# A change to a kernel

A Trainium2 kernel in raw Bass. Each change is traced through the code before it is run; then its result is given, and at the end why.

## The inputs

From the reference program:

~~~python
D_MODEL = 1024
BATCH = 1
SEQ = 512
DEPTH = 2
HEAD_DIM = 64
H_A = D_MODEL // HEAD_DIM
KV_A = 4
G_A = H_A // KV_A
WINDOW_A = 128
BLOCK_A = 128
H_B = D_MODEL // HEAD_DIM
DILATED_GROUPS = ((128, 1), (512, 4), (2048, 16))
N_GROUPS_B = len(DILATED_GROUPS)
BLOCK_B = 64
D_FF = -(-8 * D_MODEL // (3 * 256)) * 256
RMS_EPS = 1e-6
NEG = -1e30
DEPTH_2 = 1
CTX_LEN = 256
GRID_W = 64
H_M = 8
D_HM = 64
W_M = H_M * D_HM
H_R = 8
D_HR = 64
W_R = H_R * D_HR
MIX_W = W_M + W_R
W_LORA = 64
A_LORA = 64
G_LORA = 128
CONV_K = 3
CONV_CH = 2 * W_M + 3 * W_R
SECTION_WIDTHS = (W_M, W_M, W_R, W_R, W_R, W_M, W_M, 4 * H_M, W_LORA, W_LORA, A_LORA, G_LORA)
IN_COLS = sum(SECTION_WIDTHS)
SPLIT_POINTS = tuple(int(v) for v in np.cumsum(SECTION_WIDTHS)[:-1])
CHUNK = 64
N_GROUPS = 4
E_PER_GROUP = 8
N_EXPERTS = N_GROUPS * E_PER_GROUP
TOP_K_IN_GROUP = 2
D_EXPERT = 512
MOE_BLOCK = 256
ALPHA = (2.0 * DEPTH_2) ** 0.25
BETA = (8.0 * DEPTH_2) ** -0.25
DECAY_SCALE = math.exp(-0.5)
def setup_inputs(seed=0):
    out = dict(first_inputs(seed))
    for name, value in second_inputs(seed + 1).items():
        if name != "x":
            out[name + "_2"] = value
    return out
def setup_inputs(seed=0):
    import zlib
    import numpy as np
    out = dict(_drawn_inputs(seed))
    spreads = {}
    factors = {'norm_mix': 3.337,
     'sink_a': 21.344,
     'ctx_2': 3.955,
     'c_ctx_2': 3.542,
     'm_bias_i_2': 14.157,
     'm_bias_f_2': 2.698,
     'm_norm_w_2': 4.641,
     'r_kk_2': 138.409,
     'r_ka_2': 3.158,
     'r_norm_w_2': 4.119,
     'r_norm_b_2': 19.394,
     'ln2_b_2': 2.823,
     'rt_g_b_2': 19.681,
     'rt_e_b_2': 14.563}
    for name, (base, spread) in spreads.items():
        noise = np.random.default_rng([zlib.crc32(name.encode()), seed]).standard_normal(out[name].shape)
        drawn = base * np.exp(spread * noise) if base else spread * noise
        out[name] = jnp.asarray(drawn.astype(out[name].dtype))
    for name, factor in factors.items():
        out[name] = (out[name] * factor).astype(out[name].dtype)
    return out
~~~

## The kernel

This version passes the check below. Parts that the changes do not touch are left out, as marked.

~~~python
from contextlib import ExitStack
import numpy as np
import concourse.bass as bass
from concourse import mybir
F32 = mybir.dt.float32
F32R = mybir.dt.float32r
U32 = mybir.dt.uint32
ALU = mybir.AluOpType
ACT = mybir.ActivationFunctionType
AX = mybir.AxisListType
P = 128
D = 1024
DC = D // P
T = 512
TT = T // P
DH = 64
# ... lines 17 to 35 left out
        self.at, self.split, self.whole_units = 0, 0, 0
# ... lines 37 to 85 left out
def over(eng, count, step, body, least=2):
# ... lines 87 to 94 left out
    pe.matmul(dst, a[0], b[0], start=start, stop=False)
    pe.matmul(dst, a[0], b[1], start=False, stop=False)
    return pe.matmul(dst, a[1], b[0], start=False, stop=stop)
# ... lines 98 to 108 left out
    def __init__(self, ctx, nc, c, x, h, gain, name, columns=0, fresh=False):
        self.c, self.x, self.h, self.gain, self.columns, self.fresh = c, x, h, gain, columns, fresh
# ... lines 111 to 186 left out
        def sb(n, shape, dt=F32):
            return ctx.enter_context(nc.sbuf_tensor(f"{name}_{n}", shape, dt))
# ... lines 189 to 195 left out
        sq = Squares(c, x, squares_of, (squares, added_up))
        gate_done, silu_ready, whole_ready, hidden_hi_ready, hidden_ready, down_done, added = normed.use(rest)
        bank = c.bank
# ... lines 199 to 313 left out
        self.c, self.src, self.parts, self.rows, self.scale, self.shift, self.kept = c, src, parts, rows, scale, shift, kept
# ... lines 315 to 358 left out
    def place(self, act):
        for k in range(DC):
            act.wait_ge(self.scaled, k + 1)
            act.activation(self.src[:, k, :], self.src[:, k, :], ACT.Identity, bias=self.shift(k), scale=self.scale(k)).then_inc(self.placed, 1)
            if k >= 1:
                self.high(act, k - 1)
        self.high(act, DC - 1)
# ... lines 366 to 373 left out
        sq = Squares(c, x, ctx.enter_context(nc.sbuf_tensor(f"{name}_squares", [P, 2, T], F32)), (squared, added_up))
        bank = c.bank
# ... lines 376 to 455 left out
    bank = c.bank
# ... lines 457 to 548 left out
        def sb(n, shape):
            return ctx.enter_context(nc.sbuf_tensor(f"ada_{n}", shape, F32))
# ... lines 551 to 553 left out
        self.spread, self.pick, self.rows = sb("spread", [P, DC, ADA_WIDE]), sb("pick", [P, ADA_WIDE]), sb("rows", [P, self.n_out * P])
# ... lines 555 to 574 left out
        rows = self.rows[:, :].rearrange("p (m q i) -> p q m i", q=ADA_TILES, i=ADA_WIDE)
# ... lines 576 to 594 left out
def attention_stage(nc, c, w, items, name, sink, project=None, modulation=None):
# ... lines 596 to 601 left out
    with ExitStack() as ctx:
        def sb(n, shape):
            return ctx.enter_context(nc.sbuf_tensor(f"{name}_{n}", shape, F32))
# ... lines 605 to 616 left out
        per = project.chunks if project else 0
# ... lines 618 to 634 left out
        def chunks_after(i):
            if not project or i >= N:
                return []
            pair, j = i // in_pair + 1, i % in_pair
# ... lines 639 to 643 left out
        with nc.Block() as block:
# ... lines 645 to 662 left out
            def _(pe):
                def pair_chunk(pair, j, ks=range(DC)):
                    n = pair * per + j
                    if ks[0] == 0:
                        before = n - 1 if n < per else n
# ... lines 668 to 677 left out
                def transposes(i, half):
                    n = 2 * i + half
                    pe.wait_ge(prob_scaled, n + 1)
                    before = n - 2 if DEEP == 2 or i >= N - in_pair + 1 or len(PT(i, half)) == 2 else n - 1
# ... lines 682 to 823 left out
def attention_a_items(q, k_, v, dist, o):
    items = []
    for m in range(DC):
        heads = [m // 4 * 8 + m % 4 + 4 * half for half in range(2)]
        kvs = [m // 4 * 2 + half for half in range(2)]
        rows = [slice(half * DH, (half + 1) * DH) for half in range(2)]
        for b in range(TT):
            first, last = max(0, b - 1), min(TT, b + 2)
# ... lines 832 to 842 left out
        rows = [slice(half * DH, (half + 1) * DH) for half in range(2)]
# ... lines 844 to 855 left out
class ProjectB:
# ... lines 857 to 861 left out
    def copy(self, eng, w, pair, j, done, copied):
        n = pair * self.chunks + j
        if n % 2 == 0:
            eng.wait_ge(done, n // 2 + 1)
        else:
            eng.wait_ge(w.used, w.at + n // 2 + 1)
        src, dst, rstd = self.bank_of(pair, j), self.qk[pair % 2][:, j, :], self.c.rstd[:, :]
        if j != 1:
            src, rstd = (v.rearrange("p (i r) -> p r i", r=4) for v in (src, rstd))
            dst = dst.rearrange("p (r i) -> p r i", r=4)
        if j % 2 == 0:
            eng.scalar_tensor_tensor(out=dst, in0=src, scalar=self.scale[:, pair:pair + 1], in1=rstd, op0=ALU.mult, op1=ALU.mult).then_inc(copied, 1)
        else:
            eng.tensor_tensor(dst, src, rstd, ALU.mult).then_inc(copied, 1)
# ... lines 876 to 948 left out
NH = 8
# ... lines 950 to 974 left out
        self.z, self.sq = room[:, 0:DC, :], room[:, DC:DC + 2, :]
# ... lines 976 to 982 left out
        for to, of in self.loads:
# ... lines 984 to 1048 left out
    def step(ins, wait=True):
# ... lines 1050 to 1056 left out
class Gates:
# ... lines 1058 to 1063 left out
        g.bm, g.rows = self.b, (self.low, self.reset, self.m)
    def use(self, semaphores):
        (self.dve_step, self.neg_ready, self.exp_ready, self.ln_ready, self.pre_ready, self.post_ready, self.turned, self.cleared) = semaphores
    def vector(self, dve):
# ... lines 1068 to 1072 left out
        step = chain_of(dve, self.dve_step)
# ... lines 1074 to 1083 left out
        for side, rev in ((slice(0, 32), False), (slice(32, GR), True)):
# ... lines 1085 to 1096 left out
        for d in range(2):
            side = slice(SIDE[d], SIDE[d] + 8)
# ... lines 1099 to 1123 left out
def project_in_stage(nc, c, w, h, u, pads, entry, gates, constants):
# ... lines 1125 to 1146 left out
    with nc.Block() as block:
# ... lines 1148 to 1163 left out
        def _(pe):
            entry.tensor(pe)
            for n, (kind, m) in enumerate(items):
# ... lines 1167 to 1171 left out
                first = P // 2 if kind == "lf" else 0
                wide = P // 2 if kind in ("la", "li", "lf") else P
# ... lines 1174 to 1195 left out
        def _(act):
# ... lines 1197 to 1204 left out
            for n, (kind, m) in enumerate(items):
# ... lines 1206 to 1224 left out
                elif kind in ("li", "lf"):
                    dst, b = (u.li, u.bias[0:64, 0:1]) if kind == "li" else (u.lf, u.bias[0:64, 1:2])
# ... lines 1227 to 1237 left out
        def _(dve):
            entry.vector(dve)
            for m in range(CONV_CHUNKS):
# ... lines 1241 to 1245 left out
                def weight(dy, dx):
                    col = COLS["conv"] + (3 * dy + dx) * CONV_CHUNKS + m
# ... lines 1248 to 1303 left out
def mlstm_stage(nc, c, u, g, hsum):
    with ExitStack() as ctx:
        def sb(n, shape):
            return ctx.enter_context(nc.sbuf_tensor(f"ml_{n}", shape, F32))
# ... lines 1308 to 1322 left out
        with nc.Block() as block:
# ... lines 1324 to 1393 left out
            def _(dve):
# ... lines 1395 to 1420 left out
                for n, (d, p, t) in enumerate(steps):
# ... lines 1422 to 1437 left out
                    if t >= 2:
                        for q in range(2):
# ... lines 1440 to 1454 left out
                            hs = hsum[:, t - 2, :].rearrange("p (m a e) -> p a m e", a=2, e=DH)[:, q, :, :]
# ... lines 1456 to 1465 left out
LEVELS = 7
def rwkv_prepare_stage(nc, c, u, r, f, rates_of, mask_loads):
    N = 2 * MC
    RB = 2
    with ExitStack() as ctx:
        def sb(n, shape):
            return ctx.enter_context(nc.sbuf_tensor(f"rp_{n}", shape, F32))
# ... lines 1473 to 1482 left out
        sq = early[:, 0:2 * TA].rearrange("p (i t) -> p i t", t=TA)
# ... lines 1484 to 1494 left out
        col = lambda name, m: c.cols[:, COLS[name] + m:COLS[name] + m + 1]
# ... lines 1496 to 1505 left out
        with nc.Block() as block:
            @block.sync
            def _(sp):
# ... lines 1509 to 1511 left out
                for i, (m, d) in enumerate(order):
                    sp.wait_ge(m_done, i + 1)
                    first = ORDER[d][0]
# ... lines 1515 to 1682 left out
            def _(dve):
# ... lines 1684 to 1716 left out
                dve.tensor_copy(heads.rearrange("p m (a q) -> p (m a) q", a=2), c.ident[:, 0:P:16].unsqueeze(2).broadcast_to([P, 2 * MC, DH])).then_inc(heads_ready, 1)
                dve.wait_ge(square_summed, MC)
                dve.tensor_scalar(rn[:, :], c.wide[3][:, 0:TA], 1e-24, None, ALU.max).then_inc(safe_ready, 1)
# ... lines 1720 to 1751 left out
def rwkv_stage(nc, c, r, f, masks, hsum, mixed, mo, room):
    with ExitStack() as ctx:
        def sb(n, shape, dt=F32):
            return ctx.enter_context(nc.sbuf_tensor(f"rw_{n}", shape, dt))
        both = range(2)
        G = [nc.alloc_sbuf_tensor_at("rw_G0", [P, 2, NH, 4 * P], F32, offset=room.ring_at), sb("G1", [P, 2, NH, 4 * P])]
        F = [nc.alloc_sbuf_tensor_at("rw_F0", [P, 2, MC, 4, P], F32, offset=room.x_at), sb("F1", [P, 2, MC, 4, P])]
        X, XT = [sb(f"X{d}", [P, 2, NH, DH]) for d in both], [sb(f"XT{d}", [P, 2, NH, DH]) for d in both]
        full = [sb(f"full{d}", [P, NH, P]) for d in both]
        Q = [sb(f"Q{d}", [P, NH, DH]) for d in both]
        tm = [sb(f"tm{d}", [P, 2, DM]) for d in both]
# ... lines 1763 to 1769 stand in the diff
        fresh = c.semaphores("rw", [f"{n}{d}" for n in names for d in both] + ["norm_step", "var_ready", "root_ready", "normed", "turned", "mixed",
                                                                               "x_taken"])
        loaded = fresh[0:2], fresh[2:4]
        (au_done, filled, x_started, pair_done, pair_masked, xt_started, q_done, q_ready, xx_done, x_ready, diagonal_ready, cleared,
         tm_done, tm_copied, base_done, base_ready, u_done, u_ready, y_done, y_added, gain_done, s2_ready,
         s_ready, baseT_done, baseT_ready) = [fresh[n:n + 2] for n in range(4, 2 * len(names), 2)]
        norm_step, var_ready, root_ready, normed, turned, mixed_ready, x_taken = fresh[2 * len(names):]
        QB, XB, XTB = c.bank[0], c.bank[1], c.bank[2:4]
        side = [c.bank[4:6], c.bank[6:8]]
        half = [slice(0, DH), slice(DH, P)]
        LAST = LEVELS - 1
        def tile(p, d):
# ... lines 1782 to 1787 stand in the diff
            return slice(4 * g, 4 * g + 4)
        def earlier_x(p, k, d, g):
            return SLOTS * ((LAST - 1) * p + k - 1) + 2 * g + d
        def source(d):
            return d
        def by_four(bank, at):
            return bank[:, at:at + 4 * DH].rearrange("p (h t) -> p h t", h=4)
        with nc.Block() as block:
            @block.sync
            def _(sp):
                for p in range(TAT):
                    for d in both:
# ... lines 1800 to 1806 left out
                        sp.dma_start(F[d][:, p % 2, :, :, :], f.scratch[d, tile(p, d)]).then_inc(loaded[p % 2][d], 16)
            @block.gpsimd
            def _(pool):
                def fill(p, d):
                    if p >= 2:
                        pool.wait_ge(xx_done[d], step_no(p - 2, LAST, 1) + 1)
                        pool.wait_ge(diagonal_ready[d], 4 * (p - 1))
                    for y in (X, XT):
                        pool.tensor_copy(y[d][:, p % 2, :, :], masks.ident[:, :].unsqueeze(1).broadcast_to([P, NH, DH])).then_inc(filled[d], 1)
                def diagonal(p, d, g):
                    pool.wait_ge(x_ready[d], step_no(p, LAST - 1, g) + 1)
                    if p >= 1:
                        pool.wait_ge(u_done[d], p)
                    for b in both:
                        pool.tensor_copy(full[d][half[b], group(g), half[b]], XT[d][half[b], p % 2, group(g), :]).then_inc(diagonal_ready[d], 1)
# ... lines 1822 to 1837 left out
            def _(pe):
                def starts(p, d):
                    pe.wait_ge(loaded[p % 2][d], 16 * (p // 2 + 1))
                    if p >= 2:
                        pe.wait_ge(s_ready[d], p)
                    elif p == 1:
                        pe.wait_ge(mixed_ready, MC)
# ... lines 1845 to 1851 stand in the diff
                    if m == 0:
                        pe.wait_ge(x_started[d], 2 * (p + 1))
                    else:
                        pe.wait_ge(pair_masked[d], p * NH + 2 * m)
# ... lines 1856 to 1870 stand in the diff
                        pe.wait_ge(pair_masked[d], p * NH + 4 * g + 4)
                    else:
# ... lines 1873 to 1889 stand in the diff
                        pe.wait_ge(xt_started[d], 4 * p + 2 * g + 2)
                    if n >= 1:
# ... lines 1892 to 1909 stand in the diff
                        for m in range(MC):
                            mm = pe.transpose(side[d][a][:, m * P:(m + 1) * P], F[d][:, p % 2, m, 2 + a, :], c.ident[:, :])
                        mm.then_inc(tm_done[d], 1)
                def chain(p, d, part):
                    t = tile(p, d)
                    pairs_of_heads = [(m, [(a, half[a], slice((2 * m + a) * DH, (2 * m + a + 1) * DH)) for a in both]) for m in range(MC)]
                    if part == 0:
                        if p < TAT - 1:
                            pe.wait_ge(tm_copied[d], 2 * (p + 1))
                        else:
                            pe.wait_ge(pair_masked[d], TAT * NH)
                        pe.wait_ge(s_ready[d], p + 1)
                        for m, heads in pairs_of_heads:
                            ts = slice(m * P, (m + 1) * P)
                            def state(first):
                                for a, rows, hs in heads:
                                    mm = pe.matmul(side[d][0][rows, ts], S[d][rows, m, :], F[d][rows, p % 2, m, 0, :], start=first, stop=not first)
# ... lines 1927 to 1933 stand in the diff
                                values(False)
                            else:
                                values(True)
                                mm = state(False)
# ... lines 1938 to 1943 left out
                    elif part == 2:
                        pe.wait_ge(base_ready[d], p + 1)
                        pe.wait_ge(x_ready[d], step_no(p, LAST, 1) + 1)
# ... lines 1947 to 1954 left out
                    else:
                        pe.wait_ge(u_ready[d], 2 * p + 2)
                        if t >= 2:
                            for m, heads in pairs_of_heads:
                                ts = slice(m * P, (m + 1) * P)
                                def state(first):
                                    for a, rows, hs in heads:
                                        mm = pe.matmul(side[d][0][rows, ts], S[d][rows, m, :], F[d][rows, p % 2, m, 1, :], start=first, stop=not first)
# ... lines 1963 to 1971 stand in the diff
                                    state(True)
                                    mm = corrected(False)
                                else:
                                    corrected(True)
# ... lines 1976 to 1985 left out
                def turn_hidden():
                    pe.wait_ge(normed, TT)
                    for m in range(MC):
                        for t in range(TT):
                            mm = pe.transpose(side[m // 2][m % 2][:, t * P:(t + 1) * P], hsum[:, t, m * P:(m + 1) * P], c.ident[:, :])
# ... lines 1991 to 1993 left out
                for m in range(MC):
                    for d in both:
                        pairs(0, d, m)
                for p in range(TAT):
# ... lines 1998 to 2010 stand in the diff
                                    turn(p - 1, at)
                                elif at in (2, 3):
                                    chain(p - 1, at - 2, 0)
                                elif at in (4, 5):
# ... lines 2015 to 2031 left out
            def _(dve):
                for d in both:
                    dve.memset(S[d][:, :, :], 0.0).then_inc(s_ready[d], 1)
                    dve.memset(full[d][half[1 - source(d)], :, half[source(d)]], 0.0).then_inc(cleared[d], 1)
                def start_x(p, d):
                    dve.wait_ge(au_done[d], p + 1)
                    dve.wait_ge(filled[d], 2 * p + 2)
                    for a in both:
                        dve.copy_predicated(X[d][:, p % 2, a:NH:2, :], masks.level[:, d, 0, :].unsqueeze(1).broadcast_to([P, MC, DH]),
                                            by_four(side[d][a], 0)).then_inc(x_started[d], 1)
# ... lines 2042 to 2055 stand in the diff
                        dve.copy_predicated(X[d][:, p % 2, group(g), :], masks.level[:, d, k, :].unsqueeze(1).broadcast_to([P, 4, DH]),
                                            by_four(XB, 0)).then_inc(x_taken, 1)
                        dve.copy_predicated(XT[d][:, p % 2, group(g), :], masks.level[:, 1 - d, k, :].unsqueeze(1).broadcast_to([P, 4, DH]),
                                            by_four(XTB[d], 0)).then_inc(x_ready[d], 1)
                    else:
                        a = source(d)
                        if p >= 1:
                            dve.wait_ge(u_done[d], p)
                        dve.tensor_copy(full[d][half[a], group(g), half[1 - a]], by_four(XTB[d], 0)[half[a]]).then_inc(x_ready[d], 1)
                def finish(p, d):
# ... lines 2066 to 2076 left out
                    if p < TAT - 1:
                        dve.tensor_tensor(S2[d][:, :, :], S[d][:, :, :], by_four(side[d][1], 0), ALU.add).then_inc(s2_ready[d], 1)
# ... lines 2079 to 2084 left out
                def center_hidden(t):
# ... lines 2086 to 2091 left out
                    dve.tensor_scalar(st[:, t, 1, :], st[:, t, 1, :], 1.0 / DH, LN_EPS, ALU.mult, ALU.add).then_inc(var_ready, 1)
                def scale_hidden(t):
# ... lines 2094 to 2096 left out
                    dve.tensor_tensor(x, x, st[:, t, 3, :].unsqueeze(2).broadcast_to([P, NH, DH]), ALU.mult).then_inc(normed, 1)
# ... lines 2098 to 2132 left out
                grow(TAT - 1, LAST, 1, 1)
# ... lines 2134 to 2136 left out
            def _(act):
                def carry_q(p, k, d, g):
                    n = step_no(p, k, g)
                    act.wait_ge(q_done[d], n + 1)
                    if n >= 2:
                        act.wait_ge(xx_done[d], n - 1)
                    rows = slice(0, P) if k < LAST else half[1 - source(d)]
                    act.copy(Q[d][rows, group(g), :], by_four(QB, 0)[rows]).then_inc(q_ready[d], 1)
                def carry_turned(p, d):
                    for a in both:
                        act.wait_ge(tm_done[d], 2 * p + a + 1)
                        act.copy(tm[d][:, a, :], side[d][a]).then_inc(tm_copied[d], 1)
                def carry(p, d, part):
                    if part == 0:
                        act.wait_ge(baseT_done[d], p + 1)
                        act.copy(baseT[d], side[d][0].rearrange("p (m t) -> p m t", t=P)).then_inc(baseT_ready[d], 1)
                    elif part == 1:
                        act.wait_ge(base_done[d], p + 1)
                        act.copy(base[d][:, :, :], side[d][1].rearrange("p (h e) -> p h e", e=DH)).then_inc(base_ready[d], 1)
                    else:
                        act.wait_ge(u_done[d], p + 1)
                        for a in both:
                            act.copy(U[d][:, group(a), :], by_four(side[d][a], 0)).then_inc(u_ready[d], 1)
                for p in range(TAT):
                    for k in range(1, LEVELS):
                        for s in range(SLOTS):
# ... lines 2163 to 2173 left out
                            elif at in (3, 5, 7, 9):
                                t = at // 2 - 1
                                act.wait_ge(var_ready, t + 1)
                                act.activation(st[:, t, 2, :], st[:, t, 1, :], ACT.Sqrt).then_inc(root_ready, 1)
# ... lines 2178 to 2180 left out
class HeadNorm:
    NAMES = ("hn_heads_ready", "hn_summed", "hn_centered", "hn_squared", "hn_square_summed", "hn_var_ready", "hn_root_ready", "hn_rstd_ready",
             "hn_gain_ready", "hn_spread", "hn_shift_ready", "hn_scaled", "hn_gained", "hn_mixed_ready", "x_back")
    def __init__(self, ctx, nc, c, mixed, g, bonus):
        self.c, self.g, self.bonus = c, g, bonus
        self.y = [mixed[:, MC + m, :] for m in range(MC)]
        self.sq, self.gain = (ctx.enter_context(nc.sbuf_tensor(f"hn_{n}", [P, MC, T], F32)) for n in ("sq", "gain"))
        self.rstd = ctx.enter_context(nc.sbuf_tensor("hn_rstd", [P, T], F32))
# ... lines 2189 to 2194 left out
    def col(self, name, m):
        return self.c.cols[:, COLS[name] + m:COLS[name] + m + 1]
# ... lines 2197 to 2255 left out
        self.step = chain_of(dve, self.norm_step)
# ... lines 2257 to 2270 left out
def route_stage(nc, c, w, o, x, kept, g, bonus, rows, hT, consts, loads, route, tokens):
    NR = E_GROUPS + EXPERTS
    rt, rt_bias, iota, earlier, pairs = consts
    with ExitStack() as ctx:
        def sb(n, shape, dt=F32):
            return ctx.enter_context(nc.sbuf_tensor(f"rt_{n}", shape, dt))
# ... lines 2277 to 2279 left out
        eg, sums, group = sb("eg", [P, TT, E_GROUPS]), sb("sums", [P, TT, 8]), sb("group", [P, TT])
# ... lines 2281 to 2296 left out
        before, total = counts[:, 0:TT * EXPERTS], counts[:, TT * EXPERTS:]
# ... lines 2298 to 2520 left out
def experts_stage(nc, c, w, route, tokens, pair_rows, rows_of, rows_loaded):
    ALL = U_EXPERT * EXPERTS
    base = w.at
    with ExitStack() as ctx:
        def sb(n, shape, dt=F32):
            return ctx.enter_context(nc.sbuf_tensor(f"ex_{n}", shape, dt))
        w_hi, w_lo = [sb(f"w_hi{i}", [P, UNIT], F32R) for i in range(RING)], [sb(f"w_lo{i}", [P, UNIT], F32R) for i in range(RING)]
        rows, results = route.tokens, sb("results", [P, 2, D])
# ... lines 2529 to 2538 left out
        GATE, UP, DOWN, XT, HT = c.bank[0], c.bank[1], c.bank[2:4], c.wide[2], c.bank[6]
# ... lines 2540 to 2735 left out
        def sb(n, shape):
            return ctx.enter_context(nc.sbuf_tensor(f"tail_{n}", shape, F32))
        both, x = sb("both", [P, TT, 2, D]), route.normed
# ... lines 2739 to 2783 left out
class Bag:
    pass
def second_block(nc, c, w, a, x, mod, mod1, mod_rows, ctx_parts, out, upto, dump):
    with ExitStack() as block_ctx:
        def sb(n, shape, dt=F32):
            return block_ctx.enter_context(nc.sbuf_tensor(n, shape, dt))
        c.same = sb("same", [P, P])
# ... lines 2791 to 2797 left out
        def at(part, which=0, plus=False):
            return lambda k: (mod1 if plus else mod)[:, part * DC + k, which:which + 1]
        with ExitStack() as mixer_ctx:
            def sm(n, shape, dt=F32):
                return mixer_ctx.enter_context(nc.sbuf_tensor(n, shape, dt))
# ... lines 2803 to 2816 left out
            with ExitStack() as in_ctx:
                def si(n, shape, dt=F32):
                    return in_ctx.enter_context(nc.sbuf_tensor(n, shape, dt))
# ... lines 2820 to 2822 left out
                with ExitStack() as m_ctx:
                    def smm(n, shape, dt=F32):
                        return m_ctx.enter_context(nc.sbuf_tensor(n, shape, dt))
# ... lines 2826 to 2830 left out
                    with ExitStack() as p_ctx:
                        def sp_(n, shape, dt=F32):
                            return p_ctx.enter_context(nc.sbuf_tensor(n, shape, dt))
# ... lines 2834 to 2854 left out
                    g.sc = nc.alloc_sbuf_tensor_at("ml_sc", [P, 4, 4, P], F32, offset=c.ring_at)
                    g.hout = raw[:, 2 * DM:3 * DM].rearrange("p (i e t) -> p i e t", i=2, t=DH)
                    g.qi, g.decay = view(4096, 2 * MC, T).rearrange("p (d m) t -> p d m t", d=2), smm("decay", [P, 2, MC, TAT])
                    g.ktm = view(8192, TAT, DM)
                    g.kw, g.expo = view(2048, 2, DM), view(3072, 8, P).rearrange("p (i e) t -> p i e t", i=2)
                    gates_stage(nc, c, u, g, [(r.lowrank[:, :, :], a["lowrank"])])
# ... lines 2861 to 2870 stand in the diff
                rwkv_prepare_stage(nc, c, u, r, f, a["rates"], masks.loads)
            with ExitStack() as r_ctx:
                rwkv_stage(nc, c, r, f, masks, hsum, mixed, u.mo, c)
            if upto == 8:
# ... lines 2875 to 2877 left out
            hT, rows = late[:, 8192:8192 + 2 * D].rearrange("p (i k t) -> p i k t", i=2, t=P), Bag()
# ... lines 2879 to 2884 left out
        rows, rows_loaded = Bag(), nc.alloc_semaphore("tail_rows_loaded")
        rows.gate, rows.scale, rows.shift = [sb(f"tail_row_{n}", [P, D])[:, :] for n in ("g2", "ln2_g", "ln2_b")]
# ... lines 2887 to 2892 left out
COLS = {}
def columns(names):
    at = 0
    for n, wide in names:
# ... lines 2897 to 2903 left out
def first_block(nc, c, w, a, x, mod, mod1, mod_rows, ctx_parts, upto, dump):
    with ExitStack() as first:
        h = tuple(first.enter_context(nc.sbuf_tensor(n, [P, DC, T], F32R)) for n in ("h_hi", "h_lo"))
        w.hi = [first.enter_context(nc.sbuf_tensor(f"unit_hi{i}", [P, UNIT], F32R)) for i in range(2)]
        c.rstd, c.squares = (first.enter_context(nc.sbuf_tensor(n, [P, T], F32)) for n in ("rstd", "squares"))
        c.rstd_columns = first.enter_context(nc.sbuf_tensor("rstd_columns", [P, 2, TT], F32))
        with ExitStack() as layer:
            def sl(n, shape):
                return layer.enter_context(nc.sbuf_tensor(n, shape, F32))
            q, k_, v, o = sl("q_a", [P, DC, T]), sl("k_a", [P, 2, T]), sl("v_a", [P, TT, 2 * P]), sl("o_a", [P, DC, T])
            dist, sink, scale = sl("dist_a", [P, 3 * P]), sl("sink", [P, HEADS]), sl("q_scale_a", [P, DC])
            cond, ada_b, ctx_in = sl("cond", [P, DC, 2]), sl("ada_b", [P, 6 * DC]), sl("ctx_in", [P, DC, CTX])
            project_a_stage(nc, c, w, h, x, a["x"], a["ident"], COLS["norm_mix0"], q, k_, v, (scale[:, :], a["q_scale_a"]),
                            [(dist[:, :], a["dist_a"]), (sink[:, :], a["sink"].partition_broadcast(P)), (cond[:, :, :], a["cond"]),
                             (ada_b[:, :], a["ada_b"]), (ctx_in[:, :, :], a["ctx"])])
            with ExitStack() as m_ctx:
                modulation = Modulation(m_ctx, nc, c, w, cond[:, :, :], ada_b[:, :], mod, mod1)
                attention_stage(nc, c, w, attention_a_items(q, k_, v, dist, o), "att_a", sink, modulation=modulation)
            parts = [layer.enter_context(nc.sbuf_tensor(f"ctx_{n}", [P, DC, CTX], F32R)) for n in ("hi", "lo")]
            context = ContextNorm(c, ctx_in, parts, layer.enter_context(nc.sbuf_tensor("ctx_rows", [P, 3, CTX], F32)),
                                  lambda k: mod1[:, DC + k, 1:2], lambda k: mod[:, k, 1:2], ctx_parts)
            out_stage(nc, c, w, o, h, x, "out_a", context=context)
        if upto == 1:
            return dump(x)
        rows = [(mod_rows[n].rearrange("(k p) -> p k", p=P), source[:, part * DC:(part + 1) * DC, 0])
                for n, source, part in ((GATE1, mod, 2), (SHIFT2, mod, 3), (SCALE2, mod1, 4), (GATE2, mod, 5))]
        ffn_stage(nc, c, w, h, x, COLS["norm_ffn0"], "ffn0", rows=rows)
        if upto == 2:
            return dump(x)
        with ExitStack() as layer:
            def sl(n, shape, dt=F32):
                return layer.enter_context(nc.sbuf_tensor(n, shape, dt))
            v = sl("v_b", [P, 3, TT, D])
            kept, o = nc.dram_tensor("x_kept", [P, DC, T], F32, kind="Internal").ap(), x
            qk = [sl(f"qk{i}", [P, 6, T]) for i in range(2)]
            dist, scale = sl("dist_b", [P, TT, T + 2 * P], mybir.dt.bfloat16), sl("q_scale_b", [P, DC])
            values_b_stage(nc, c, w, h, x, COLS["norm_mix1"], v,
                           (dist[:, :, :], a["dist_b"]), [(scale[:, :], a["q_scale_b"]), (kept, x[:, :, :])])
            attention_stage(nc, c, w, attention_b_items(qk, v, dist, o), "att_b", None, ProjectB(c, h, qk, scale))
            out_stage(nc, c, w, o, h, x, "out_b", kept=kept)
        if upto == 3:
            return dump(x)
        ffn_stage(nc, c, w, h, x, COLS["norm_ffn1"], "ffn1", COLS["norm_final"], ahead=0)
        if upto == 4:
            return dump(x)
        return True
def program(nc, a, out, upto=99, dump=None):
    with ExitStack() as ctx:
        def sb(n, shape, dt=F32):
            return ctx.enter_context(nc.sbuf_tensor(n, shape, dt))
# ... lines 2954 to 2960 left out
        c.wide = [ctx.enter_context(nc.psum_tensor(f"wide{i}", [P, 1024], F32)) for i in range(4)]
        c.bank = [c.wide[i // 2][:, i % 2 * 512:(i % 2 + 1) * 512] for i in range(8)]
# ... lines 2963 to 2982 left out
        mod_rows = nc.dram_tensor("mod_rows", [4, D], F32, kind="Internal").ap()
        ctx_parts = [nc.dram_tensor(n, [P, DC, CTX], F32, kind="Internal").ap() for n in ("normed_ctx_hi", "normed_ctx_lo")]
# ... lines 2985 to 3013 left out
        for half in range(2):
# ... lines 3015 to 3023 left out
    at = np.cumsum([0, DM, DM, DM, DM, DM, DM, DM, 4 * NH, 64, 64, 64, P])
# ... lines 3025 to 3049 left out
def query_scales():
    heads_a = [[m // 4 * 8 + m % 4 + 4 * half for half in range(2)] for m in range(DC)]
    heads_b = [[2 * m + half for half in range(2)] for m in range(DC)]
    return [np.repeat(np.array([[DH ** -0.5 / -slopes()[h] for h in hs] for hs in heads], np.float32).T, DH, 0) for heads in (heads_a, heads_b)]
def mixer_constants():
    pair = np.zeros((P, 8, P), np.float32)
    for d in range(2):
        for h in range(NH):
            pair[SIDE[d] + h, d * MC + h // 2, h % 2 * DH:h % 2 * DH + DH] = 1
    i = np.arange(P)
    same = (i[:, None] // DH == i[None, :] // DH).astype(np.float32)
# ... lines 3061 to 3067 stand in the diff
    since = [np.concatenate([u_.astype(np.float32) - u_[:, mid:mid + 1], u_[:, mid:mid + 1], whole], 1) for u_, mid in zip(upto, (DH - 1, DH))]
    level = np.zeros((P, 2, LEVELS - 1, P), np.uint32)
    for k in range(LEVELS - 1):
        in_block = i[:, None] >> (k + 1) == i[None, :] >> (k + 1)
        high, low = i[:, None] >> k & 1, i[None, :] >> k & 1
        level[:, 0, k, :] = in_block & (high == 1) & (low == 0)
        level[:, 1, k, :] = in_block & (high == 0) & (low == 1)
# ... lines 3075 to 3085 left out
    of = lambda name: i[name + "_2"][0].reshape(-1)
# ... lines 3087 to 3129 left out
~~~

## The check

Each version is built for the chip and then run in the instruction-level simulator with its race detector on. The run must end, and the outputs must be finite and agree with the reference within bounds. A version can fail by a data race, a semaphore race, a deadlock, NaN or inf, wrong values, a read of memory that it has not written, or a refusal by the build. The simulator fills memory that was never written with NaN and refuses most reads of bytes that still belong to an earlier tile.

## Change 1, to the kernel above

~~~diff
--- before.py
+++ after.py
@@ -1763,7 +1763,8 @@
         base, U = [sb(f"base{d}", [P, NH, DH]) for d in both], [sb(f"U{d}", [P, NH, DH]) for d in both]
         baseT = [base[d][:, :, :].rearrange("p h e -> p (h e)").rearrange("p (m t) -> p m t", t=P) for d in both]
         S, S2 = [sb(f"S{d}", [P, MC, DH]) for d in both], [sb(f"S2{d}", [P, MC, DH]) for d in both]
-        sq, st = base[0][:, :, :].rearrange("p h e -> p (h e)"), sb("st", [P, TT, 4, NH])
+        sq = base[0][:, :, :].rearrange("p h e -> p (h e)")
+        st = U[0][:, 0:2, :].rearrange("p i (t h) -> p (i t h)", h=NH).rearrange("p (t n h) -> p t n h", t=TT, n=4)
         names = ("loaded0", "loaded1", "au_done", "filled", "x_started", "pair_done", "pair_masked", "xt_started", "q_done", "q_ready",
                  "xx_done", "x_ready", "diagonal_ready", "cleared", "tm_done", "tm_copied", "base_done", "base_ready", "u_done",
                  "u_ready", "y_done", "y_added", "gain_done", "s2_ready", "s_ready", "baseT_done", "baseT_ready")
@@ -1782,6 +1783,16 @@
             return ORDER[d][p]
         def place(h):
             return h % 2 * 4 + h // 2
+        def crossed(h):
+            return h % 4 != 3
+        def home(h, b):
+            return half[1 - b] if crossed(h) else half[b]
+        def col(h, i, wide=1):
+            at = (i if crossed(h) else (i - 1) % 4) * P
+            return slice(at, at + wide * P)
+        def first_block(h, b):
+            at = col(h, 0).start + b * DH
+            return slice(at, at + DH)
         def step_no(p, k, g):
             return 2 * (LAST * p + k - 1) + g
         def group(g):
@@ -1845,7 +1856,7 @@
                     for h in range(NH):
                         rows, m = half[h % 2], h // 2
                         for b in both:
-                            mm = pe.matmul(side[d][h % 2][half[1 - b], m * DH:(m + 1) * DH], F[d][rows, p % 2, m, 0, half[b]],
+                            mm = pe.matmul(side[d][h % 2][home(h, b), m * DH:(m + 1) * DH], F[d][rows, p % 2, m, 0, half[b]],
                                            F[d][rows, p % 2, m, 2, half[b]], start=True, stop=True)
                     mm.then_inc(au_done[d], 1)
                 def pairs(p, d, m):
@@ -1856,15 +1867,15 @@
                     for h in (2 * m, 2 * m + 1):
                         rows = half[h % 2]
                         for b in both:
-                            pe.matmul(side[d][h % 2][half[1 - b], 0:P], F[d][rows, p % 2, m, 2, half[b]], F[d][rows, p % 2, m, 0, :], start=True, stop=True)
+                            pe.matmul(side[d][h % 2][home(h, b), col(h, 0)], F[d][rows, p % 2, m, 2, half[b]], F[d][rows, p % 2, m, 0, :], start=True, stop=True)
                     for h in (2 * m, 2 * m + 1):
                         rows = half[h % 2]
-                        pe.matmul(side[d][h % 2][:, P:2 * P], F[d][rows, p % 2, m, 2, :], F[d][rows, p % 2, m, 1, :], start=True, stop=True)
+                        pe.matmul(side[d][h % 2][:, col(h, 1)], F[d][rows, p % 2, m, 2, :], F[d][rows, p % 2, m, 1, :], start=True, stop=True)
                     for h in (2 * m, 2 * m + 1):
                         rows = half[h % 2]
                         ar = F[d][rows, p % 2, m, 0:2, :].rearrange("p a t -> p (a t)")
-                        pe.matmul(side[d][h % 2][:, 2 * P:4 * P], F[d][rows, p % 2, m, 3, :], ar, start=True, stop=True).then_inc(pair_done[d], 1)
-                def q_step(p, k, d, g):
+                        pe.matmul(side[d][h % 2][:, col(h, 2, 2)], F[d][rows, p % 2, m, 3, :], ar, start=True, stop=True).then_inc(pair_done[d], 1)
+                def q_waits(p, k, d, g):
                     n = step_no(p, k, g)
                     if k == 1:
                         pe.wait_ge(x_started[d], 2 * (p + 1))
@@ -1873,17 +1884,17 @@
                         pe.wait_ge(x_ready[d], step_no(p, k - 1, g) + 1)
                     if n + d >= 1:
                         pe.wait_ge(q_ready[1 - d], n + d)
-                    for e in range(4):
-                        h = 4 * g + e
-                        dst = QB[:, e * DH:(e + 1) * DH]
-                        if k < LAST:
-                            for b in both:
-                                mm = pe.matmul(dst[half[b]], G[d][half[1 - b], p % 2, h, half[b]], X[d][half[1 - b], p % 2, h, :], start=True, stop=True)
-                        else:
-                            a = source(d)
-                            mm = pe.matmul(dst[half[1 - a]], G[d][half[1 - a], p % 2, h, half[1 - a]], X[d][half[1 - a], p % 2, h, :], start=True, stop=True)
-                    mm.then_inc(q_done[d], 1)
-                def xx_step(p, k, d, g):
+                def q(p, k, d, g, e):
+                    h = 4 * g + e
+                    dst = QB[:, e * DH:(e + 1) * DH]
+                    if k < LAST:
+                        for b in both:
+                            mm = pe.matmul(dst[half[b]], G[d][home(h, b), p % 2, h, first_block(h, b)], X[d][home(h, b), p % 2, h, :], start=True, stop=True)
+                    else:
+                        a = source(d)
+                        mm = pe.matmul(dst[half[1 - a]], G[d][home(h, a), p % 2, h, first_block(h, 1 - a)], X[d][home(h, a), p % 2, h, :], start=True, stop=True)
+                    return mm
+                def xx_waits(p, k, d, g):
                     n = step_no(p, k, g)
                     pe.wait_ge(q_ready[d], n + 1)
                     if k == 1:
@@ -1892,18 +1903,53 @@
                         pe.wait_ge(x_ready[d], n)
                     if k < LAST and earlier_x(p, k, d, g) >= 1:
                         pe.wait_ge(x_taken, earlier_x(p, k, d, g))
+                def xt(p, k, d, g, e):
+                    h = 4 * g + e
+                    dst = XTB[d][:, e * DH:(e + 1) * DH]
+                    if k < LAST:
+                        for b in both:
+                            mm = pe.matmul(dst[half[b]], Q[d][half[b], h, :], XT[d][half[b], p % 2, h, :], start=True, stop=True)
+                    else:
+                        a = source(d)
+                        mm = pe.matmul(dst[half[a]], Q[d][half[1 - a], h, :], XT[d][half[1 - a], p % 2, h, :], start=True, stop=True)
+                    return mm
+                def x(p, k, d, g, e):
+                    h = 4 * g + e
+                    dst = XB[:, e * DH:(e + 1) * DH]
+                    for b in both:
+                        mm = pe.matmul(dst[home(h, b)], XT[d][half[b], p % 2, h, :], Q[d][half[b], h, :], start=True, stop=True)
+                    return mm
+                def q_step(*step):
+                    q_waits(*step)
                     for e in range(4):
-                        h = 4 * g + e
-                        x, xt = XB[:, e * DH:(e + 1) * DH], XTB[d][:, e * DH:(e + 1) * DH]
-                        if k < LAST:
-                            for b in both:
-                                pe.matmul(xt[half[b]], Q[d][half[b], h, :], XT[d][half[b], p % 2, h, :], start=True, stop=True)
-                            for b in both:
-                                mm = pe.matmul(x[half[1 - b]], XT[d][half[b], p % 2, h, :], Q[d][half[b], h, :], start=True, stop=True)
-                        else:
-                            a = source(d)
-                            mm = pe.matmul(xt[half[a]], Q[d][half[1 - a], h, :], XT[d][half[1 - a], p % 2, h, :], start=True, stop=True)
-                    mm.then_inc(xx_done[d], 1)
+                        mm = q(*step, e)
+                    mm.then_inc(q_done[step[2]], 1)
+                def xx_step(*step):
+                    xx_waits(*step)
+                    for e in range(4):
+                        mm = xt(*step, e)
+                        if step[1] < LAST:
+                            mm = x(*step, e)
+                    mm.then_inc(xx_done[step[2]], 1)
+                def q_and_xx(step, before):
+                    if step[1] == LAST or before[1] == LAST:
+                        q_step(*step)
+                        xx_step(*before)
+                        return
+                    q_waits(*step)
+                    q(*step, 0)
+                    q(*step, 3)
+                    xx_waits(*before)
+                    xt(*before, 0)
+                    x(*before, 0)
+                    q(*step, 1)
+                    xt(*before, 3)
+                    xt(*before, 1)
+                    x(*before, 1)
+                    q(*step, 2).then_inc(q_done[step[2]], 1)
+                    x(*before, 3)
+                    xt(*before, 2)
+                    x(*before, 2).then_inc(xx_done[before[2]], 1)
                 def turn(p, d):
                     pe.wait_ge(pair_masked[d], min(p + 2, TAT) * NH)
                     for a in both:
@@ -1927,7 +1973,7 @@
                                 return mm
                             def values(first):
                                 for a, rows, hs in heads:
-                                    mm = pe.matmul(side[d][0][rows, ts], r.vtm[:, t, hs], G[d][:, p % 2, 2 * m + a, 2 * P:3 * P], start=first, stop=not first)
+                                    mm = pe.matmul(side[d][0][rows, ts], r.vtm[:, t, hs], G[d][:, p % 2, 2 * m + a, col(2 * m + a, 2)], start=first, stop=not first)
                                 return mm
                             if m % 2 == 0:
                                 state(True)
@@ -1963,9 +2009,9 @@
                                     return mm
                                 def corrected(first):
                                     for a, rows, hs in heads:
-                                        pe.matmul(side[d][0][rows, ts], r.vtm[:, t, hs], G[d][:, p % 2, 2 * m + a, 3 * P:4 * P], start=first, stop=False)
+                                        pe.matmul(side[d][0][rows, ts], r.vtm[:, t, hs], G[d][:, p % 2, 2 * m + a, col(2 * m + a, 3)], start=first, stop=False)
                                     for a, rows, hs in heads:
-                                        mm = pe.matmul(side[d][0][rows, ts], U[d][:, place(2 * m + a), :], G[d][:, p % 2, 2 * m + a, P:2 * P],
+                                        mm = pe.matmul(side[d][0][rows, ts], U[d][:, place(2 * m + a), :], G[d][:, p % 2, 2 * m + a, col(2 * m + a, 1)],
                                                        start=False, stop=not first)
                                     return mm
                                 if m % 2 == 0:
@@ -1998,13 +2044,14 @@
                     for k in range(1, LEVELS):
                         for s in range(SLOTS):
                             d, g = s % 2, s // 2
-                            q_step(p, k, d, g)
                             if s >= 1:
-                                xx_step(p, k, (s - 1) % 2, (s - 1) // 2)
+                                q_and_xx((p, k, d, g), (p, k, (s - 1) % 2, (s - 1) // 2))
                             elif k >= 2:
-                                xx_step(p, k - 1, 1, 1)
+                                q_and_xx((p, k, d, g), (p, k - 1, 1, 1))
                             elif p >= 1:
-                                xx_step(p - 1, LAST, 1, 1)
+                                q_and_xx((p, k, d, g), (p - 1, LAST, 1, 1))
+                            else:
+                                q_step(p, k, d, g)
                             at = SLOTS * (k - 1) + s
                             if p >= 1:
                                 if at in (0, 1):
@@ -2042,14 +2089,18 @@
                 def mask_pairs(p, d, m):
                     for h in (2 * m, 2 * m + 1):
                         dve.wait_ge(pair_done[d], p * NH + h + 1)
-                        dve.tensor_tensor(G[d][:, p % 2, h, :], side[d][h % 2], masks.pair[:, d, :], ALU.mult).then_inc(pair_masked[d], 1)
+                        dve.tensor_tensor(G[d][:, p % 2, h, :], side[d][h % 2], masks.pair[:, d, 0:4 * P] if crossed(h) else masks.pair[:, d, P:5 * P],
+                                          ALU.mult).then_inc(pair_masked[d], 1)
                     if m % 2 == 1:
                         g = m // 2
                         dve.wait_ge(pair_masked[d], p * NH + 4 * g + 4)
                         for b in both:
-                            dve.copy_predicated(XT[d][half[b], p % 2, group(g), :],
-                                                masks.level[half[1 - b], 1 - d, 0, :].unsqueeze(1).broadcast_to([DH, 4, DH]),
-                                                G[d][half[1 - b], p % 2, group(g), half[b]]).then_inc(xt_started[d], 1)
+                            dve.copy_predicated(XT[d][half[b], p % 2, 4 * g + 3, :], masks.level[half[b], 1 - d, 0, :],
+                                                G[d][half[b], p % 2, 4 * g + 3, first_block(3, b)])
+                        for b in both:
+                            dve.copy_predicated(XT[d][half[b], p % 2, 4 * g:4 * g + 3, :],
+                                                masks.level[half[1 - b], 1 - d, 0, :].unsqueeze(1).broadcast_to([DH, 3, DH]),
+                                                G[d][half[1 - b], p % 2, 4 * g:4 * g + 3, half[b]]).then_inc(xt_started[d], 1)
                 def grow(p, k, d, g):
                     dve.wait_ge(xx_done[d], step_no(p, k, g) + 1)
                     if k < LAST:
@@ -2861,10 +2912,10 @@
                     mlstm_stage(nc, c, u, g, hsum)
                     if upto == 7:
                         return dump(hsum)
-                masks, wide = Bag(), 2 * 4 * P + 2 * (LEVELS - 1) * DH + DH
+                masks, wide = Bag(), 2 * 5 * P + 2 * (LEVELS - 1) * DH + DH
                 masks_at = (nc.sbuf_base + nc.sbuf_bytes_remaining - 4 * wide) // 32 * 32
-                masks.pair = nc.alloc_sbuf_tensor_at("pair_mask", [P, 2, 4 * P], F32, offset=masks_at)
-                masks.level = nc.alloc_sbuf_tensor_at("level_mask", [P, 2, LEVELS - 1, DH], U32, offset=masks_at + 4 * 2 * 4 * P)
+                masks.pair = nc.alloc_sbuf_tensor_at("pair_mask", [P, 2, 5 * P], F32, offset=masks_at)
+                masks.level = nc.alloc_sbuf_tensor_at("level_mask", [P, 2, LEVELS - 1, DH], U32, offset=masks_at + 4 * 2 * 5 * P)
                 masks.ident = nc.alloc_sbuf_tensor_at("half_ident", [P, DH], F32, offset=masks_at + 4 * (wide - DH))
                 masks.loads = [(masks.ident[:, :], a["half_ident"]), (masks.level[:, :, :, :], a["level_mask"]), (masks.pair[:, :, :], a["pair_mask"])]
                 r.a, r.kh, r.kmod = u.conv[:, 0:MC, :], u.conv[:, MC:2 * MC, :], u.conv[:, 3 * MC:4 * MC, :]
@@ -3061,7 +3112,7 @@
     before = [i[:, None] < i[None, :], i[:, None] > i[None, :]]
     upto = [b | np.eye(P, dtype=bool) for b in before]
     never = np.stack([np.where(u_, 0, -1e30) for u_ in upto], 1).astype(np.float32)
-    pair_mask = np.stack([np.concatenate([np.roll(b, DH, 0), u_, b, u_], 1) for b, u_ in zip(before, upto)], 1).astype(np.float32)
+    pair_mask = np.stack([np.concatenate([np.roll(b, DH, 0), u_, b, u_, b], 1) for b, u_ in zip(before, upto)], 1).astype(np.float32)
     token = P * np.arange(TT)[None, :, None] + i[:, None, None] + np.zeros((1, 1, 2), int)
     pairs = np.stack([token, 2 * token + np.arange(2)], 3).transpose(0, 2, 1, 3).astype(np.float32) + 1
     whole = np.ones((P, 1), bool)
~~~

### Trace

1. Hunks in order.
 - `st` moves from its own tensor to a view of `U[0][:, 0:2, :]`.
 - New helpers `crossed`, `home`, `col`, `first_block` give heads 3 and 7 another placement.
 - `starts` writes `side[d][h % 2][home(h, b), ...]`; `pairs` writes through `col`.
 - `q_step`/`xx_step` split into waits, `q`, `xt`, `x`, and `q_and_xx` interleaves them (QB, XB, XTB, `q_done`, `xx_done`).
 - `values`/`corrected` read G through `col`.
 - The main loop calls `q_and_xx`.
 - `mask_pairs` picks mask columns by head and splits the XT start.
 - `pair_mask` grows from 4P to 5P, on chip and in the host array.

2. `st` view: U[0][:, 0:2, :] has 2*64 = 128 elements, and t=4, n=4, h=8 is 128. The 64 inner elements are contiguous, so both rearranges are legal.
 Could ACT write U[0] while the norm still uses `st`? The printed Sqrt branch is at 3, 5, 7, 9, the alternative to `if p >= 1`. ACT's U copy waits `u_done[d] >= p + 1`. PE reaches that chain after `turn_hidden`, which has `pe.wait_ge(normed, TT)`, and `starts` at p == 1 waits for `mixed_ready`. `normed` comes from `scale_hidden`, the last reader of `st`. That chain orders the reuse.

3. Placement for h=0: home(0,0)=64:128, col(0,0)=0:128, first_block(0,1)=64:128, as before.
 For h=3: home(3,0)=0:64, and col gives i=0 → 384:512, i=1 → 0:128, i=2 wide 2 → 128:384, i=3 → 256:384.
 The mask P:5P is u_, b, u_, b. Columns 0:128 get u_ (i=1), 128:256 get b (i=2), 256:384 get u_ (i=3), 384:512 get unrolled b (i=0). `values` reads col 2, `corrected` reads cols 3 and 1. The values match.

4. Are `q` operands consistent? For h=3, b=1, G rows 64:128 at columns 448:512 meet X rows 64:128, which is block 1 of each. For LAST, d=0, a=0: h=3 takes G[0:64, 448:512] with X[0:64]; h=0 takes G[64:128, 64:128] with X[64:128]. Both are block 0 by block 1. Contraction partitions match in both. X starts and updates go to home(h, b). The level mask depends on position within a 64-block for k up to 5, so both halves hold the same pattern. Values are right.

5. XT start: h=3 copies G[half[b], 384+64b : 448+64b] under a [64, 64] mask in the same half; the other three heads use the crossed form. The first two copies carry no increment. Does PE then read XT[.., 3] unordered? `xt_started` is raised by later copies on the same engine, and the Trainium skill's PSUM page calls VectorE's queue strict FIFO. `x_ready` already covers X this way, since the X write raises only `x_taken`. DVE also waits `pair_masked >= p*NH + 4g + 4` before reading G. The count per (p, g) stays 2. Ordered.

6. Semaphores in `q_and_xx`, first trip: (0,1,0,0) uses `q_step`. Then step (0,1,1,0), before (0,1,0,0): `q_waits` needs `q_ready[0] >= 1`, met by ACT after the first `q_done`. `xx_waits` needs `q_ready[0] >= 1`, already met. No q of the current step is needed by it. The last q, q(2), raises `q_done[1]` and the last x raises `xx_done[0]`; matmuls complete in program order.
 Middle trip (1,3,0,0), before (1,2,1,1): before's q was issued one call earlier, so its `q_ready` can be raised. At LAST the old order is kept. The final `grow(TAT - 1, LAST, 1, 1)` still has a matching xx step among omitted lines. No cycle appears.

7. Space: the mask gains 2*128*4 = 1024 bytes, and `st` frees 4*4*8*4 = 512. The level offset moves to 4*2*5*P = 5120 and `wide` has the same term, so the mask regions do not overlap each other. The full total cannot be formed; its deciding lines are omitted.

8. Which array tiles write QB? `q` takes its row tile from home(h, b) and its column tile from `dst[half[b]]`.
 Head 0: b=0 is row tile 64, QB partitions 0:64; b=1 is row tile 0, QB 64:128.
 Head 3: b=0 is row tile 0, QB 0:64; b=1 is row tile 64, QB 64:128.
 Before the change every head of one step kept one row tile per half of QB, so no quadrant had two row tiles within a step.

9. Does anything separate them now? The first call is `q_step(0, 1, 0, 0)`: e=2 writes QB[0:64, 128:192] from row tile 64 and e=3 writes QB[0:64, 192:256] from row tile 0, with no wait between. In `q_and_xx`, `q(*step, 0)` is followed directly by `q(*step, 3)`.
 Disjoint columns do not help: the Trainium skill's PSUM page says two TensorE writes from different row tiles of one tiling mode into one bank and quadrant collide, and that software must synchronise them. Its TensorE page says matmuls on different tiles run concurrently, starting about 4 ns apart. Completion in order does not prevent overlapping writes.

10. Could sharing an array cell serialise them? Head 2 uses (64,0) then (0,64); head 3 uses (0,0) then (64,64). None of the four 64x64 tiles repeats, so no shared tile holds head 3 back. At N=64 each is a short stream, yet the second head starts within the first's stream and drain. The suspicion stays open as a bank conflict.

11. XB: crossed x writes 0:64 from row tile 64, x(3) writes 0:64 from row tile 0. Between x(1) and x(3) stands q(2), and between x(3) and x(2) stands xt(2), with no wait either. XTB keeps one row tile per half within a step. `starts` and `pairs` use `side[d][h % 2]` with row tile h % 2, so they keep row tiles in separate banks.

12. LAST, d=0: heads 0, 1, 2 write QB 64:128 from row tile 64 and head 3 from row tile 0, in direct succession. The same conflict recurs there.

13. Weighing: values, counts, aliasing and mask layout hold. The only fault found is unordered writes from two row tiles into one quadrant of QB, present from the first q step, then in XB. The space total is a smaller unknown. Whether the detector reports this TensorE pair is the remaining doubt. The forecast is a PSUM bank conflict at the first q step, between heads 2 and 3.

Verdict before the run: it fails with a data race (chance of passing: 40 in 100).

### Result

The version failed with a data race.

~~~text
PsumBankConflict: PSUM bank conflict (core 0): PE WRITE(wide0) and the earlier PE WRITE(wide0) both use PSUM bank 0, partitions 0-31, and nothing orders them: the earlier instruction is PE instruction #9161 and engine PE is only synchronized with PE instructions through #9140. PSUM collision: two Tensor Engine matmuls from different row tiles (stationary operands at SBUF partitions 64 and 0, tiling mode 64x64) write the same PSUM bank quadrant (partitions 0-63 and 0-63) without ordering. The PE array runs different row tiles of one tiling mode concurrently; on trn2 this is NRT error 1004 (PSUM_COLLISION) at 4 or more fp32 columns per matmul and silently wrong sums at 1-2 columns.
Prior Instruction I-14812 :  PE Matmult out=[dt.float32@wide0_set+128:[[1024, 64], [1, 64]]] in=[dt.float32@rw_X0_set+65664:[[1024, 64], [1, 64]], dt.float32@rw_G0_14499_set+525312:[[8192, 64], [1, 64]]] start_tensor_calc=True stop_tensor_calc=True tile_size=(64, 64) tile_position=(64, 0) 
Current Instruction I-14814 :  PE Matmult out=[dt.float32@wide0_set+192:[[1024, 64], [1, 64]]] in=[dt.float32@rw_X0_set+192:[[1024, 64], [1, 64]], dt.float32@rw_G0_14499_set+1920:[[8192, 64], [1, 64]]] start_tensor_calc=True stop_tensor_calc=True tile_size=(64, 64) tile_position=(0, 0) 
~~~

## Trying a fix

Step 9 found it: `wide0_set+128` is head 2 at tile (64, 0), `wide0_set+192` head 3 at (0, 0), both in QB. Steps 11 and 12 name the same slip in XB and at LAST. Head 3's `q` and `x` need a bank apart, ordered against its readers: `XTB[d]`'s spare columns.

~~~diff
--- before.py
+++ after.py
@@ -1885,7 +1885,9 @@
                     if n + d >= 1:
                         pe.wait_ge(q_ready[1 - d], n + d)
+                    if n >= 1:
+                        pe.wait_ge(x_ready[d], n)
                 def q(p, k, d, g, e):
                     h = 4 * g + e
-                    dst = QB[:, e * DH:(e + 1) * DH]
+                    dst = QB[:, e * DH:(e + 1) * DH] if crossed(h) else XTB[d][:, 4 * DH:5 * DH]
                     if k < LAST:
                         for b in both:
@@ -1916,5 +1918,5 @@
                 def x(p, k, d, g, e):
                     h = 4 * g + e
-                    dst = XB[:, e * DH:(e + 1) * DH]
+                    dst = XB[:, e * DH:(e + 1) * DH] if crossed(h) else XTB[d][:, 5 * DH:6 * DH]
                     for b in both:
                         mm = pe.matmul(dst[home(h, b)], XT[d][half[b], p % 2, h, :], Q[d][half[b], h, :], start=True, stop=True)
@@ -2105,6 +2107,7 @@
                     dve.wait_ge(xx_done[d], step_no(p, k, g) + 1)
                     if k < LAST:
-                        dve.copy_predicated(X[d][:, p % 2, group(g), :], masks.level[:, d, k, :].unsqueeze(1).broadcast_to([P, 4, DH]),
-                                            by_four(XB, 0)).then_inc(x_taken, 1)
+                        dve.copy_predicated(X[d][:, p % 2, 4 * g + 3, :], masks.level[:, d, k, :], XTB[d][:, 5 * DH:6 * DH])
+                        dve.copy_predicated(X[d][:, p % 2, 4 * g:4 * g + 3, :], masks.level[:, d, k, :].unsqueeze(1).broadcast_to([P, 3, DH]),
+                                            by_four(XB, 0)[:, 0:3, :]).then_inc(x_taken, 1)
                         dve.copy_predicated(XT[d][:, p % 2, group(g), :], masks.level[:, 1 - d, k, :].unsqueeze(1).broadcast_to([P, 4, DH]),
                                             by_four(XTB[d], 0)).then_inc(x_ready[d], 1)
@@ -2193,5 +2196,6 @@
                         act.wait_ge(xx_done[d], n - 1)
                     rows = slice(0, P) if k < LAST else half[1 - source(d)]
-                    act.copy(Q[d][rows, group(g), :], by_four(QB, 0)[rows]).then_inc(q_ready[d], 1)
+                    act.copy(Q[d][rows, 4 * g + 3, :], XTB[d][rows, 4 * DH:5 * DH])
+                    act.copy(Q[d][rows, 4 * g:4 * g + 3, :], by_four(QB, 0)[rows, 0:3, :]).then_inc(q_ready[d], 1)
                 def carry_turned(p, d):
                     for a in both:
~~~

Within a step QB and XB keep one row tile per half, and below LAST head 3's results match `xt`'s tiles in `XTB[d]`. `x_ready[d] >= n` ends VectorE's last read there before `q` writes; `q_ready` ends ScalarE's before `xt`. Counts stay the same. The new wait could deadlock against left-out VectorE ordering, though `x_taken` already asks nearly as much. The space total and a hidden second fault remain possible; passing is more likely. Chance of passing: 79 in 100.

The patched version passed the check.

The run confirms that the patched version passes the simulator's check; it was not run on a chip. The bank split cures the fault and keeps both the placement and the interleaving. `pe.wait_ge(x_ready[d], n)` stands in `q_waits`, so it also holds back heads 0 to 2, which write only `QB`: more order than needed. It could stand just before head 3's `q`, in `q_step` and in `q_and_xx`; in `q_and_xx` that would free head 0 alone, since heads 1 and 2 follow head 3 there. No run tested a hunk alone.

## Why change 1 failed

The deciding rule is in the message and on the Trainium skill's PSUM page: different row tiles of one tiling mode must not write one bank quadrant unordered, even at disjoint columns. Before the change `half[1 - b]` served all four heads, so within a step each half of `QB` had one row tile, and `q_ready` separated the steps. A chip would be harmed: at 64 columns the page gives error 1004.

The trace in hindsight. The forecast was right. Steps 8 and 9 decided it and hold. Step 2 rested on left-out lines: the ACT condition above `elif at in (3, 5, 7, 9)` and the place of the `turn_hidden` call are not printed. The patched version keeps the `st` view and the mask sizes and passes the check, which settles step 7's space doubt. The first result settles step 13's doubt whether the checker reports a PE pair. The XB conflict of step 11 and the LAST case of step 12 were not reached by that run; the patched version moves head 3 out of both banks.

To carry over. When a change moves some heads' operands to the other partition half, list for each matmul its row tile, output bank and quadrant; two row tiles of one tiling mode that write one bank quadrant with nothing to order them can collide even at disjoint columns.
